# A change to a kernel

A Trainium2 kernel in raw Bass. Each change is traced through the code before it is run; then its result is given, and at the end why.

## The inputs

From the reference program:

~~~python
D_MODEL = 1024
BATCH = 1
SEQ = 1024
DEPTH = 2
N_MIXERS = 2
N_ATTN_LAYERS = (DEPTH + 1) // 2
N_POOL_LAYERS = DEPTH // 2
N_HEADS = 8
HEAD_DIM = D_MODEL // (2 * N_HEADS)
V_DIM = 2 * HEAD_DIM
QK_WIDTH = 2 * N_HEADS * HEAD_DIM
ROT_DIM = HEAD_DIM // 4
ROPE_THETA = 500000.0
Q_BLOCK = 128
SUBLN_EPS = 1e-5
POOL_WINDOWS = (2, 4, 8, 16)
N_POOL_GROUPS = len(POOL_WINDOWS)
POOL_GROUP_DIM = D_MODEL // N_POOL_GROUPS
N_GROUPS = 4
EXPERTS_PER_GROUP = 8
N_EXPERTS = N_GROUPS * EXPERTS_PER_GROUP
TOP_K = 2
D_EXPERT = D_MODEL // 2
MOE_BLOCK = 128
ROUTER_BIAS_SCALE = 0.01
DEEPNORM_ALPHA = (2 * DEPTH) ** 0.25
DEEPNORM_BETA = (8 * DEPTH) ** -0.25
LN_EPS = 1e-5
CHUNK = 64
EPS = 1e-6
ROPE_THETA_2 = 10000.0
RET_HEADS = 4
RET_HEAD_DIM = 64
RET_WIDTH = RET_HEADS * RET_HEAD_DIM
MLA_HEADS = 8
MLA_NOPE = 64
MLA_ROPE = 32
MLA_V = 64
MLA_WIDTH = MLA_HEADS * MLA_V
MLA_Q_RANK = 256
MLA_KV_RANK = 128
GLA_HEADS = 4
GLA_DK = 32
GLA_DV = 64
GLA_KWIDTH = GLA_HEADS * GLA_DK
def setup_inputs(seed=0):
    out = dict(first_inputs(seed))
    for name, value in second_inputs(seed + 1).items():
        if name != "x":
            out[name + "_2"] = value
    return out
def setup_inputs(seed=0):
    import zlib
    import numpy as np
    out = dict(_drawn_inputs(seed))
    spreads = {}
    factors = {'attn_lk1': 3.566,
     'attn_lq2': 4.2,
     'attn_sub_g': 4.379,
     'pool_scale': 6.112,
     'moe_b_grp_router': 6.973,
     'moe_b_exp_router': 5.045,
     'norm_w_2': 6.9,
     'ada_b_2': 2.87,
     'mla_q_norm_2': 8.0,
     'w_uq_2': 2.723,
     'mla_kv_norm_2': 8.0,
     'gla_b_g2_2': 8.0,
     'gla_norm_2': 8.0,
     'final_norm_2': 2.874}
    for name, (base, spread) in spreads.items():
        noise = np.random.default_rng([zlib.crc32(name.encode()), seed]).standard_normal(out[name].shape)
        drawn = base * np.exp(spread * noise) if base else spread * noise
        out[name] = jnp.asarray(drawn.astype(out[name].dtype))
    for name, factor in factors.items():
        out[name] = (out[name] * factor).astype(out[name].dtype)
    return out
~~~

## The kernel

This version passes the check below. Parts that the changes do not touch are left out, as marked.

~~~python
import math
from contextlib import ExitStack
import numpy as np
import concourse.bass as bass
from concourse import mybir
F32 = mybir.dt.float32
F32R = mybir.dt.float32r
I32 = mybir.dt.int32
ALU = mybir.AluOpType
ACT = mybir.ActivationFunctionType
AX = mybir.AxisListType
P = 128
SEQ = 1024
D = 1024
TILES = SEQ // P
KC = D // P
HALF = 512
HEADS = 8
HD = 64
VD = 2 * HD
QKV = 3 * D
ROT = HD // 4
LAMBDA_INIT = 0.8 - 0.6 * math.exp(0.0)
# ... lines 24 to 29 left out
DE = D // 2
OVER = 2 * SEQ // P
BLOCKS = EXPERTS + OVER
# ... lines 33 to 35 left out
RH, RD = 4, 64
MH, NOPE, ROPE_D, MV = 8, 64, 32, 64
MQ = NOPE + ROPE_D
# ... lines 39 to 41 left out
COLS = {}
# ... lines 43 to 47 left out
IN_COLS = _at
# ... lines 49 to 69 left out
    scale = RD ** -0.5
# ... lines 71 to 84 left out
class Phase:
# ... lines 86 to 91 left out
    def sb(self, name, shape, dt=F32):
        return self.stack.enter_context(self.nc.sbuf_tensor(f"{self.name}_{name}", shape, dt))
    def ps(self, name, shape):
        return self.stack.enter_context(self.nc.psum_tensor(f"{self.name}_{name}", shape, F32))
    def sem(self, name):
        s = self.nc.alloc_semaphore(f"{self.name}_{name}")
        self.sems.append(s)
        return s
# ... lines 100 to 104 left out
class Chain:
    def __init__(self, eng, sem, base=0):
        self.eng, self.sem, self.base, self.n = eng, sem, base, 0
    def __call__(self, ins):
        self.n += 1
        ins.then_inc(self.sem, 1)
        return ins
    def wait(self):
        self.eng.wait_ge(self.sem, self.base + self.n)
# ... lines 114 to 120 left out
        self.K, self.positions, self.tabs = K, positions, tabs
# ... lines 122 to 126 left out
        self.p_in, self.own, self.r_ready, self.t_ready, self.t_stored = (
            ph.sem(n) for n in ("p_in", "ang_own", "rest_ready", "tabs_ready", "tabs_stored"))
# ... lines 129 to 136 left out
        ch = Chain(dve, self.own)
        pf, ang, kf, ki = self.pf, self.ang, self.kf, self.ki
        shape = [P, TILES, RD // 2]
# ... lines 140 to 146 left out
        for n, turn in enumerate((0.25, 0.0)):
# ... lines 148 to 162 left out
    def store(self, sp):
        sp.wait_ge(self.t_ready, 1)
        sp.dma_start(self.tabs, self.t[:, :, :, :]).then_inc(self.t_stored, 16)
        sp.wait_ge(self.t_stored, 16)
# ... lines 167 to 177 left out
        self.c_in, self.b_in, self.nw_in, self.cleared, self.c_act, self.taken, self.scaled, self.step, self.m_ready, self.m_done, self.m_stored = (
            ph.sem(n) for n in ("c_in", "b_in", "nw_in", "cleared", "c_act", "ada_taken", "ada_scaled", "ada_step", "mod_ready", "mod_done", "mod_stored"))
# ... lines 180 to 231 left out
    def store(self, sp):
        sp.wait_ge(self.m_done, 2 * NCHUNK)
        sp.dma_start(self.mods.rearrange("(o l) a n -> o l a n", o=1), self.rows[0:1, :, :, :]).then_inc(self.m_stored, 16)
        sp.wait_ge(self.m_stored, 16)
# ... lines 236 to 243 left out
        self.src, self.raw = src, raw
# ... lines 245 to 253 left out
    def split_hi(self, act, ks=range(KC)):
# ... lines 255 to 258 left out
    def split_lo(self, dve, ks=range(KC)):
# ... lines 260 to 262 left out
    def wait(self, eng):
        eng.wait_ge(self.lo_ready, KC)
    def columns(self, cols, ks=range(KC)):
# ... lines 266 to 271 left out
        last = nc.tensor.matmul(acc, a[1][k], b[0][k], start=False, stop=(stop and k == n - 1))
    return last
def phase_qkv(nc, K, x, w_qkv, qkv, y=None, positions=None, tabs=None):
    SLOTS = 4
    HH = HALF // HD
    with Phase(nc, "qkv") as ph:
# ... lines 278 to 284 left out
        tp = ph.ps("tp", [P, 2, 4, P])
# ... lines 286 to 290 left out
        stored = [ph.sem(f"stored{u}") for u in range(SLOTS)]
# ... lines 292 to 300 left out
        with nc.Block() as block:
# ... lines 302 to 342 left out
            def _(pool):
                pool.memset(zero[:, :], 0.0).then_inc(zero_set, 1)
            @block.tensor
            def _(pe):
                def transposes(i):
                    pe.wait_ge(x_in[i % 2], 16 * (i // 2) + 16)
                    for b in range(2):
                        pe.wait_ge(x_lo, 2 * i + b + 1)
                        for k in range(4):
                            last = nc.tensor.transpose(tp[:, b, k, :], xin[:, i % 2, (4 * b + k) * P:(4 * b + k + 1) * P], K["ident"])
                        last.then_inc(tp_ready, 1)
                def chunk(s, u):
                    pe.wait_ge(w_lo, KC * s + KC)
                    for t in range(TILES):
# ... lines 357 to 361 left out
                        cols = slice(t * P, (t + 1) * P)
# ... lines 363 to 367 left out
            def _(act):
# ... lines 369 to 371 left out
                def x_his(i):
                    for b in range(2):
                        act.wait_ge(tp_ready, 2 * i + b + 1)
                        part_hi(act, xh[:, 4 * b:4 * b + 4, i * P:(i + 1) * P], tp[:, b, :, :]).then_inc(x_hi, 1)
# ... lines 376 to 378 left out
                def chunk(s, u):
                    first = isinstance(s, int) and s == 0
                    for t in range(TILES):
# ... lines 382 to 385 left out
                        act.copy(row[:, t % SLOTS, :], acc[:, t % SLOTS, :]).then_inc(acc_done, 1)
# ... lines 387 to 395 left out
            def _(dve):
# ... lines 397 to 399 left out
                def x_los(i):
                    for b in range(2):
                        dve.wait_ge(x_hi, 2 * i + b + 1)
                        part = (slice(None), slice(4 * b, 4 * b + 4), slice(i * P, (i + 1) * P))
                        part_lo(dve, xl[part], tp[:, b, :, :], xh[part]).then_inc(x_lo, 1)
# ... lines 405 to 407 left out
                def chunk(s, u):
                    rotated = not (isinstance(s, int) and s in (0, NCHUNK - 1))
                    for t in range(TILES):
# ... lines 411 to 413 left out
                        if rotated:
# ... lines 415 to 426 left out
                            ch(dve.tensor_tensor(r1, t1[:, 0], t1[:, 1], ALU.subtract))
# ... lines 428 to 432 left out
                            w_los(s + 1, 1 - u, t)
                x_los(0)
                for k in range(KC):
                    w_los(0, 0, k)
# ... lines 437 to 443 stand in the diff
    QK_AT = (2, 3, 4, 5)
    G = len(QK_AT) + sum(groups)
    QK_LAST = sum(groups[:QK_AT[-1] + 1]) + len(QK_AT)
    PSLOTS = 4
    diff = maps == 2
    NORM_AT = 3
    def score_banks(u):
        if u // maps < TILES // 2:
# ... lines 452 to 459 left out
    with Phase(nc, name) as ph:
        qs, ks, vs = ph.sb("q", [P, TILES, dq]), ph.sb("k", [P, TILES, dq]), ph.sb("v", [P, 2, TILES, dv])
        qT, kT = ph.sb("qT", [dq, 2, SEQ]), ph.sb("kT", [dq, 2, SEQ])
        prob = ph.sb("prob", [P, PSLOTS, maps, SEQ])
        aT = ph.sb("aT", [P, TILES, P])
        o_sb = ph.sb("o", [P, 2, TILES, dv])
        mx, bias, total, inv = (ph.sb(n, [P, U]) for n in ("mx", "bias", "total", "inv"))
        s_ps = ph.ps("s", [P, 2 * SEQ])
        tp = ph.ps("tp", [P, 2, 4, P])
        o_ps = ph.ps("o_ps", [P, 2, HALF])
        qk_in, tp_ready, tp_copied, s_ready, exp_done, bias_ready, a_ready, o_ready, o_done, own = (
            ph.sem(n) for n in ("qk_in", "tp_ready", "tp_copied", "s_ready", "exp_done", "bias_ready",
                                "a_ready", "o_ready", "o_done", "own"))
        v_in, stored = ([ph.sem(f"{n}{b}") for b in range(2)] for n in ("v_in", "stored"))
        m = Modulation(ph, *modulation) if modulation else None
        if diff:
            lq = ph.sb("lq", [P, 4, HD])
            lt = ph.sb("lt", [P, 2, HD])
            ls = ph.sb("ls", [P, 4])
# ... lines 479 to 482 left out
            l_in, l_sum, l_exp, ms_ready, norm_own, pool_own, normed = (
                ph.sem(n) for n in ("l_in", "l_sum", "l_exp", "ms_ready", "norm_own", "pool_own", "normed"))
        def scores_of(u):
            first_bank = score_banks(u)[0][0]
            return s_ps[:, first_bank * HALF:first_bank * HALF + (u // maps + 1) * P]
        banks = [s_ps[:, n * HALF:(n + 1) * HALF] for n in range(4)]
        with nc.Block() as block:
            @block.sync
            def _(sp):
                def load_qk(h):
                    sp.dma_start(qs[:, :, :], q(h)).then_inc(qk_in, 16)
                    sp.dma_start(ks[:, :, :], k(h)).then_inc(qk_in, 16)
                def load_v(h, b):
                    sp.dma_start(vs[:, b, :, :], v(h)).then_inc(v_in[b], 16)
                def store(h, b):
                    if diff:
                        sp.wait_ge(normed, h + 1)
                    else:
                        sp.wait_ge(o_done, TILES * h + TILES + 2)
                    settle(sp)
                    sp.dma_start(out(h), o_sb[:, b, :, :]).then_inc(stored[b], 16)
# ... lines 504 to 515 left out
                def turn(h, b):
                    sp.wait_ge(tp_ready, 4 + G * h + QK_LAST)
                    load_qk(h + 2)
                    if m:
                        m.load(sp, h + 1)
                    sp.wait_ge(o_ready, TILES * h + TILES)
                    load_v(h + 2, b)
                    store(h, b)
# ... lines 524 to 542 left out
                        last = nc.tensor.transpose(tp[0:piece.shape[-1], parity, n, :], piece, K["ident"])
                    last.then_inc(tp_ready, 1)
                def scores(h, b, i):
                    n = (i + 1) * P
                    for mp in range(maps):
                        u = i * maps + mp
                        pe.wait_ge(exp_done, U * h + score_banks(u)[1] + 3)
                        dst = scores_of(u)
                        for c in range(0, n, HALF):
                            w = min(HALF, n - c)
                            last = nc.tensor.matmul(dst[:, c:c + w], qT[mp * dk:(mp + 1) * dk, b, i * P:(i + 1) * P],
                                                    kT[mp * dk:(mp + 1) * dk, b, c:c + w], start=True, stop=True)
                        last.then_inc(s_ready, 1)
# ... lines 556 to 640 left out
            def _(dve):
# ... lines 642 to 668 left out
                def combine(ch, h, i):
# ... lines 670 to 673 left out
                    if diff:
                        p0, p1 = (prob[:, i % PSLOTS, mp, 0:n] for mp in range(2))
# ... lines 676 to 681 left out
                def evacuate(ch, h, b, turn, i):
                    dve.wait_ge(o_ready, TILES * h + i + 1)
                    if i == 0:
                        dve.wait_ge(stored[b], 16 * turn + 16)
                    if diff:
                        dve.tensor_copy(o_sb[:, b, i, :], o_ps[:, i % 2, 0:dv]).then_inc(o_done, 1)
                    else:
                        ch.wait()
                        dve.tensor_scalar(o_sb[:, b, i, :], o_ps[:, i % 2, 0:dv], inv[:, i:i + 1], None,
                                          ALU.mult).then_inc(o_done, 1)
                def norm(h, b):
                    ch = Chain(dve, norm_own, 2 * h)
                    dve.wait_ge(o_done, TILES * h + TILES + 2)
# ... lines 695 to 700 left out
                    dve.tensor_scalar(ms[:, :], ms[:, :], 1.0 / dv, LN_EPS, ALU.mult, ALU.add).then_inc(ms_ready, 1)
# ... lines 702 to 704 left out
                before = ch.n
# ... lines 706 to 731 left out
            if diff:
                @block.gpsimd
                def _(pool):
# ... lines 735 to 738 left out
                    def head(h, b, turn, first, last):
# ... lines 740 to 742 left out
                        ch = Chain(pool, pool_own, 2 * h + 1)
                        pool.wait_ge(ms_ready, h + 1)
                        ch(pool.tensor_tensor(rstd[:, :], ms[:, :], half[:, :], ALU.pow))
                        ch.wait()
                        o = o_sb[:, b, :, :]
                        ch(pool.tensor_tensor(o, o, rstd[:, :].unsqueeze(2).to_broadcast([P, TILES, dv]), ALU.mult))
# ... lines 749 to 754 stand in the diff
    held = stack.enter_context(nc.sbuf_tensor("constants", [P, width], F32))
    K, at = {}, 0
    for name, a in parts.items():
        K[name] = held[:, at:at + a.shape[1]]
        at += a.shape[1]
    SETTLED.append(nc.alloc_semaphore("settled"))
    with Phase(nc, "load") as ph:
        loaded = ph.sem("loaded")
        with nc.Block() as block:
            @block.sync
            def _(sp):
                sp.dma_start(held[:, :], consts).then_inc(loaded, 16)
                sp.wait_ge(loaded, 16)
    body(K)
# ... lines 769 to 775 stand in the diff
    ch.wait()
    dve.wait_ge(rstd_ready, i + 2)
    dve.scalar_tensor_tensor(out[:, :], out[:, :], rstd[:, 0:1], gb[:, 1, :], ALU.mult, ALU.add).then_inc(h_ready, 1)
def layer_norm_steps(dve, ch, r, stats, mv, ms_ready):
    for c in range(2):
        ch(dve.bn_stats(stats[:, c, :], r[:, c * HALF:(c + 1) * HALF]))
# ... lines 782 to 786 left out
def phase_out_norm(nc, K, name, mix, w_out, h_in, g, b, w_gr, b_gr, w_er, b_er, h_out, logits, weights=None):
    NL = GROUPS + EXPERTS
    with Phase(nc, name) as ph:
# ... lines 790 to 798 left out
        tp = ph.ps("tp", [P, 2, 4, P])
        acc = ph.ps("acc", [P, 2, HALF])
        lg = ph.ps("lg", [P, 1, HALF])
        small_in, x_in, res_in, tp_ready, x_hi, x_lo, hT_ready, acc_ready, r_ready = (ph.sem(n) for n in (
            "small_in", "x_in", "res_in", "tp_ready", "x_hi", "x_lo", "hT_ready", "acc_ready", "r_ready"))
        ms_ready, rstd_ready, h_ready, lg_ready, lg_done, stored, own = (ph.sem(n) for n in (
            "ms_ready", "rstd_ready", "h_ready", "lg_ready", "lg_done", "stored", "own"))
        with nc.Block() as block:
            @block.sync
            def _(sp):
                sp.dma_start(xin[:, :], mix[0:P, :]).then_inc(x_in, 16)
# ... lines 810 to 812 left out
                for n, row in enumerate((g, b)):
                    sp.dma_start(gb[:, n, :], row.partition_broadcast(P)).then_inc(small_in, 16)
                sp.dma_start(wr[:, :, 0:GROUPS], w_gr.rearrange("(k p) n -> p k n", p=P)).then_inc(small_in, 16)
                sp.dma_start(wr[:, :, GROUPS:NL], w_er.rearrange("(k p) n -> p k n", p=P)).then_inc(small_in, 16)
                sp.dma_start(br[:, 0:GROUPS], b_gr.partition_broadcast(P)).then_inc(small_in, 16)
                sp.dma_start(br[:, GROUPS:NL], b_er.partition_broadcast(P)).then_inc(small_in, 16)
                def turn(i, transposed):
                    sp.wait_ge(tp_ready, transposed)
                    sp.dma_start(xin[:, :], rows(mix, i + 1)).then_inc(x_in, 16)
                    sp.wait_ge(r_ready, 2 * i + 4)
                    sp.dma_start(res[:, :], rows(h_in, i + 1)).then_inc(res_in, 16)
                    sp.wait_ge(h_ready, i + 1)
                    sp.dma_start(rows(h_out, i), hn[:, :]).then_inc(stored, 16)
# ... lines 826 to 844 left out
                            last = nc.tensor.transpose(tp[:, bnk, k, :], xin[:, (4 * bnk + k) * P:(4 * bnk + k + 1) * P], K["ident"])
# ... lines 846 to 852 left out
                            last = nc.tensor.transpose(tp[:, bnk, k, :], hn[:, (4 * bnk + k) * P:(4 * bnk + k + 1) * P], K["ident"])
# ... lines 854 to 940 left out
            def _(pool):
                pool.memset(half[:, :], -0.5).then_inc(rstd_ready, 1)
                pool.wait_ge(rstd_ready, 1)
                with pool.Fori(0, TILES) as i:
                    pool.wait_ge(ms_ready, i + 1)
                    pool.tensor_tensor(rstd[:, :], mv[:, 1:2], half[:, :], ALU.pow).then_inc(rstd_ready, 1)
# ... lines 947 to 956 left out
        em, em2, M1, M2, M, S, R, Q, q1, Dst, tmp = (t3(n) for n in (
            "em", "em2", "M1", "M2", "M", "S", "R", "Q", "q1", "Dst", "tmp"))
# ... lines 959 to 972 left out
        own, m_ready, ranked, exp_in, exp_out, ab_ready, tok_ready = (ph.sem(n) for n in (
            "own", "m_ready", "ranked", "exp_in", "exp_out", "ab_ready", "tok_ready"))
        with nc.Block() as block:
            @block.scalar
            def _(act):
                act.wait_ge(exp_in, 1)
                act.activation(ge[:, :, :], ge[:, :, :], ACT.Exp).then_inc(exp_out, 1)
                act.wait_ge(exp_in, 2)
                act.activation(ex[:, :], ex[:, :], ACT.Exp).then_inc(exp_out, 1)
            @block.tensor
            def _(pe):
                pe.wait_ge(m_ready, 1)
                nc.tensor.matmul(pr[:, :, :], K["before"], M[:, :, :], start=True, stop=False)
                nc.tensor.matmul(pr[:, :, :], ones[:, :], S[:, :, :], start=False, stop=True)
                nc.tensor.matmul(pc[:, :], ones[:, :], S8[:, :], start=True, stop=True).then_inc(ranked, 1)
                pe.wait_ge(ab_ready, 1)
                for t in range(T):
                    for c in range(2):
                        last = nc.tensor.matmul(pt[:, :], A[:, t, c, :], B[:, t, c, :], start=(t + c == 0),
                                                stop=(t == T - 1 and c == 1))
                last.then_inc(tok_ready, 1)
# ... lines 994 to 1097 left out
class ExpertWeights(Phase):
    NAMES = ("gate", "up", "down")
    PIECES = 4
# ... lines 1101 to 1109 left out
        src = self.sources[n][e:e + 1, :, :] if isinstance(e, int) else self.sources[n][bass.ds(e, 1), :, :]
        rows_ = src.shape[-2] // self.PIECES
        width = KC * DE // self.PIECES
# ... lines 1113 to 1117 left out
def phase_experts(nc, K, name, h, weights, tok_i, blk_i, pairs_i, y):
    FC = DE // P
    PIECES = weights.PIECES
# ... lines 1121 to 1129 left out
        tp = ph.ps("tp", [P, 2, 4, P])
# ... lines 1131 to 1138 left out
        x_in, stored = ([ph.sem(f"{n}{u}") for u in range(2)] for n in ("x_in", "stored"))
# ... lines 1140 to 1188 left out
                            last = nc.tensor.transpose(tp[:, bnk, k, :], xg[:, u, (4 * bnk + k) * P:(4 * bnk + k + 1) * P], K["ident"])
# ... lines 1190 to 1202 left out
                        last = nc.tensor.transpose(hp[:, k, :], hh[:, k * P:(k + 1) * P], K["ident"])
# ... lines 1204 to 1257 left out
                def store(b, u):
                    act.wait_ge(y_done, 2 * b + 4)
                    settle(act)
                    act.dma_start(y[bass.ds(b * P, P), :], ysb[:, u, :]).then_inc(stored[u], 16)
# ... lines 1262 to 1343 left out
        small_in, idx_ready, scaled, used, ms_ready, rstd_ready, h_ready, own, norm_own = (
            ph.sem(n) for n in ("small_in", "idx_ready", "scaled", "used", "ms_ready", "rstd_ready", "h_ready", "own", "norm_own"))
        h_in, y_in, stored = ([ph.sem(f"{n}{u}") for u in range(2)] for n in ("h_in", "y_in", "stored"))
        PAIRS = TILES // 2
# ... lines 1348 to 1352 left out
                def store(i, u):
                    sp.wait_ge(h_ready, i + 1)
                    sp.dma_start(rows(out, i), hn[:, u, :]).then_inc(stored[u], 16)
# ... lines 1356 to 1395 left out
            def _(act):
                with act.Fori(0, PAIRS) as p:
                    for u in range(2):
                        i = 2 * p + u
                        act.wait_ge(h_in[u], 16 * p + 16)
                        act.activation(hin[:, u, :], hin[:, u, :], ACT.Copy, scale=ALPHA).then_inc(scaled, 1)
# ... lines 1402 to 1443 left out
        lsb = ph.sb("ls", [P, D])
# ... lines 1445 to 1451 left out
        tp = ph.ps("tp", [P, 2, 4, P])
# ... lines 1453 to 1455 left out
        w_in_s, small_in, tp_ready, tp_copied, u_ready, u_copied, p_ready, y_ready, y_done, stored, own, padded = (
            ph.sem(n) for n in ("w_in", "small_in", "tp_ready", "tp_copied", "u_ready", "u_copied", "p_ready",
                                "y_ready", "y_done", "stored", "own", "padded"))
# ... lines 1459 to 1482 left out
                            last = nc.tensor.transpose(tp[:, b, k, :], xin[:, i % XB, (4 * b + k) * P:(4 * b + k + 1) * P], K["ident"])
# ... lines 1484 to 1494 left out
                def outputs(g):
                    pe.wait_ge(p_ready, CG * (g + 1))
                    for t in range(TILES):
                        if t % 2 == 0:
                            pe.wait_ge(y_done, TILES // 2 * g + t // 2 + 1)
                        for k in range(CG):
                            last = nc.tensor.matmul(yp[:, t // 2 % 2, t % 2 * PG:(t % 2 + 1) * PG], pT[:, k, t * P:(t + 1) * P],
                                                    wg[:, g, k, :], start=(k == 0), stop=(k == CG - 1))
                        if t % 2:
                            last.then_inc(y_ready, 1)
# ... lines 1505 to 1549 left out
                def outputs(g):
                    if g > 0:
                        dve.wait_ge(stored, 16 * g)
                    for t in range(0, TILES, 2):
                        dve.wait_ge(y_ready, TILES // 2 * g + t // 2 + 1)
                        dve.tensor_tensor(ysb[:, t:t + 2, :], yp[:, t // 2 % 2, :].rearrange("p (a c) -> p a c", a=2),
                                          lsb[:, g * PG:(g + 1) * PG].unsqueeze(1).to_broadcast([P, 2, PG]), ALU.mult).then_inc(y_done, 1)
# ... lines 1557 to 1564 left out
def phase_project(nc, K, name, x, w_in, q_norm, w_uq, kv_norm, w_ukv, mod, tabs, proj, mq, mk, mkv):
    PIECES = [(COLS["mz"][0], COLS["mz"][1]), (COLS["mq"][0], COLS["mkr"][1]), (COLS["rq"][0], COLS["rk"][1]),
# ... lines 1567 to 1572 left out
    with Phase(nc, name) as ph:
# ... lines 1574 to 1582 left out
        ks = ph.sb("ks", [P, 4, 16])
# ... lines 1584 to 1589 left out
        tp = ph.ps("tp", [P, 2, 4, P])
        acc = ph.ps("acc", [P, AB, HALF])
        lt = ph.ps("lt", [P, 4, P])
# ... lines 1593 to 1601 left out
        stored = [ph.sem(f"stored{u}") for u in range(SLOTS)]
# ... lines 1603 to 1608 left out
        with nc.Block() as block:
# ... lines 1610 to 1648 left out
            def _(pool):
                ch = Chain(pool, pool_own)
                ch(pool.memset(half[:, :], -0.5))
                ch.wait()
                for i in range(TILES):
                    pool.wait_ge(x_sq, i + 1)
                    ch(pool.tensor_scalar(ms_x[:, i:i + 1], ss[:, i:i + 1], 1.0 / D, RMS_EPS, ALU.mult, ALU.add))
                    ch.wait()
                    pool.tensor_tensor(rstd[:, i:i + 1], ms_x[:, i:i + 1], half[:, 0:1], ALU.pow).then_inc(x_pow, 1)
                for i in range(TILES):
                    pool.wait_ge(ms_ready, i + 1)
                    pool.tensor_tensor(lr[:, :], ms[:, :], half[:, 0:2], ALU.pow).then_inc(lr_ready, 1)
            @block.tensor
            def _(pe):
                def transposes(i):
                    pe.wait_ge(h_ready, i + 1)
                    for b in range(2):
                        pe.wait_ge(h_lo, 2 * i + b + 1)
                        for k in range(4):
                            last = nc.tensor.transpose(tp[:, b, k, :], h[:, i % 2, (4 * b + k) * P:(4 * b + k + 1) * P], K["ident"])
                        last.then_inc(tp_ready, 1)
# ... lines 1670 to 1672 left out
                        last = nc.tensor.transpose(lt[:, k, :], lat[:, j % 2, k * P:(k + 1) * P], K["ident"])
# ... lines 1674 to 1755 left out
            def _(dve):
# ... lines 1757 to 1763 left out
                def h_los(i):
                    for b in range(2):
                        dve.wait_ge(h_hi, 2 * i + b + 1)
                        part = (slice(None), slice(4 * b, 4 * b + 4), slice(i * P, (i + 1) * P))
# ... lines 1768 to 1827 left out
                for s, t, n in steps:
# ... lines 1829 to 1838 left out
                    dve.sem_inc(row_done, 1)
                    if s + 1 < NP:
                        for k in split_turn(t):
                            w_los(s + 1, k)
# ... lines 1843 to 1853 stand in the diff
        w = ph.sb("w", [P, KC, D])
        g2 = ph.sb("g2", [GRANK, P])
        bg = ph.sb("bg", [P, 1])
        gn = ph.sb("gn", [P, GDV])
        gate = ph.sb("gate", [P, D])
        row = ph.sb("row", [P, IN_COLS])
        vv = ph.sb("vv", [P, 2, 256])
        mo = ph.sb("mo", [P, MH * MV])
# ... lines 1862 to 1887 left out
        S = {n: ph.sem(n) for n in (
# ... lines 1889 to 1895 left out
        with nc.Block() as block:
            @block.sync
            def _(sp):
                def load_row(i):
                    sp.dma_start(row[:, :], rows(proj, i)).then_inc(S["row_in"], 16)
                def load_values(i):
                    r = rows(proj, i)
                    for n, c in enumerate(("rv", "gv")):
                        sp.dma_start(vv[:, n, :], r[:, COLS[c][0]:COLS[c][1]]).then_inc(S["v_in"], 16)
                    sp.dma_start(mo[:, :], rows(mla_o, i)).then_inc(S["v_in"], 16)
                def store(i):
                    sp.wait_ge(S["xn_ready"], i + 1)
                    sp.dma_start(rows(out, i), xn[:, :]).then_inc(S["stored"], 16)
                def turn(i):
                    sp.wait_ge(S["zg_ready"], i + 1)
                    sp.wait_ge(S["rs_ready"], i + 1)
                    load_row(i + 1)
                    sp.wait_ge(S["mix_ready"], i + 1)
                    load_values(i + 1)
# ... lines 1915 to 2091 left out
                act.sem_inc(S["stored"], 16)
# ... lines 2093 to 2104 left out
            def _(dve):
# ... lines 2106 to 2135 left out
                def tile(i, finished=None):
                    ch = Chain(dve, S["own"], n_tile * i + 1)
# ... lines 2138 to 2167 left out
                    dve.sem_inc(S["q_ready"], 1)
# ... lines 2169 to 2190 left out
                    dve.sem_inc(S["s_ready"], 1)
                    dve.wait_ge(S["o_ready"], i + 1)
# ... lines 2193 to 2224 left out
def program(nc, A, consts, out):
    def scratch(name, *shape):
        return nc.dram_tensor(f"scratch_{name}", shape, F32, kind="Internal").ap()
    qkv, mix, y = scratch("qkv", SEQ, QKV), scratch("mix", SEQ, D), scratch("y", BLOCKS * P, D)
    h = [scratch(f"h{n}", SEQ, D) for n in range(4)]
    proj, mla_o, x1 = scratch("proj", SEQ, IN_COLS), scratch("mla_o", SEQ, MH * MV), scratch("x1", SEQ, D)
    mods, tabs = scratch("mods", 2, 3, D), scratch("tabs", P, 2, TILES, RD // 2)
    mq, mk, mkv = scratch("mq", SEQ, MH * MQ), scratch("mk", SEQ, MH * MQ), scratch("mkv", SEQ, MH * (NOPE + MV))
    with ExitStack() as stack:
        def held(name, shape, dt=F32):
# ... lines 2235 to 2240 stand in the diff
            with ExpertWeights(nc, f"weights{l}", A["moe_w_gate"][l], A["moe_w_up"][l], A["moe_w_down"][l]) as weights:
                phase_out_norm(nc, K, f"out{l}", mix, mix_w, h_in, A["ln_g"][l, 0:1, :], A["ln_b"][l, 0:1, :],
                               A["moe_w_grp_router"][l], A["moe_b_grp_router"][r, :], A["moe_w_exp_router"][l],
# ... lines 2244 to 2246 left out
            phase_combine(nc, K, f"combine{l}", h_mid, y, gates, dest_i, A["ln_g"][l, 1:2, :], A["ln_b"][l, 1:2, :], h_out)
        def body(K):
            x = A["x"][0]
            phase_qkv(nc, K, x, A["attn_w_qkv"][0], qkv, y, A["positions_2"], tabs)
            diff_attention(nc, K, qkv, [A[f"attn_{n}"] for n in ("lq1", "lk1", "lq2", "lk2")], A["attn_sub_g"], mix,
                           (A["c_2"], A["ada_w_2"], A["ada_b_2"], A["norm_w_2"], mods))
            moe_layer(K, 0, A["attn_w_o"][0], x, h[0], h[1])
            phase_pool(nc, K, h[1], A["pool_w_in"][0], A["pool_w_grp"][0], A["pool_scale"], A["inverse_counts"], mix)
            moe_layer(K, 1, A["pool_w_out"][0], h[1], h[2], h[3])
            src = h[3]
            for l in range(2):
                r = slice(l, l + 1)
# ... lines 2259 to 2265 stand in the diff
                src = x1
        with_constants(nc, stack, consts, body)
_INS = ["x", "attn_w_qkv", "attn_w_o", "attn_lq1", "attn_lk1", "attn_lq2", "attn_lk2", "attn_sub_g", "pool_w_in",
# ... lines 2269 to 2290 left out
~~~

## The check

Each version is built for the chip and then run in the instruction-level simulator with its race detector on. The run must end, and the outputs must be finite and agree with the reference within bounds. A version can fail by a data race, a semaphore race, a deadlock, NaN or inf, wrong values, a read of memory that it has not written, or a refusal by the build. The simulator fills memory that was never written with NaN and refuses most reads of bytes that still belong to an earlier tile.

## Change 1, to the kernel above

~~~diff
--- before.py
+++ after.py
@@ -437,7 +437,7 @@
                 each_chunk(dve, chunk)
 def transpose_banks(n):
     return (n + 3) // 4
-def phase_attention(nc, K, name, q, k, v, out, maps, dk, dv, mask, scale, lam_parts=None, sub_g=None, modulation=None):
+def phase_steps(nc, K, name, q, k, v, out, maps, dk, dv, mask, scale, lam_parts=None, sub_g=None, modulation=None):
     dq = maps * dk
     U = TILES * maps
     groups = [transpose_banks(i + 1) for i in range(TILES)]
@@ -749,6 +749,293 @@
                         ch.wait()
                         pool.tensor_tensor(o, o, gsub[:, :].unsqueeze(1).to_broadcast([P, TILES, dv]), ALU.mult).then_inc(normed, 1)
                     each_head(pool, head)
+def phase_attention(nc, K, name, q, k, v, out, maps, dk, dv, mask, scale, totals, lam_parts=None):
+    PAIRS = TILES // 2
+    N = HEADS * PAIRS
+    EXPS = 2 * maps
+    BIASES = maps + 1
+    dq = maps * dk
+    diff = maps == 2
+    B0, B1, SM = 0, 4, 8
+    def tiles_of(n):
+        i = n % PAIRS
+        return TILES - 1 - i, i
+    def turned(n):
+        j, h = (n + 5) % 4, (n + 5) // 4
+        return ("k", "k", "q", "q")[j], j % 2, h
+    with Phase(nc, name) as ph:
+        qs, ks, vs = ph.sb("q", [P, TILES, dq]), ph.sb("k", [P, TILES, dq]), ph.sb("v", [P, 2, TILES, dv])
+        qT, kT = ph.sb("qT", [dq, 2, SEQ]), ph.sb("kT", [dq, 2, SEQ])
+        wide, narrow = ph.sb("wide", [P, 2, maps, SEQ]), ph.sb("narrow", [P, 2, maps, HALF])
+        aT = ph.sb("aT", [P, 12, P])
+        o_sb = ph.sb("o", [P, 2, TILES, dv])
+        bias = ph.sb("bias", [P, 2, EXPS])
+        ratio = ph.sb("ratio", [P, 2, 2])
+        identr, maskr = ph.sb("identr", [P, P], F32R), ph.sb("maskr", [P, P], F32R)
+        s_ps = ph.ps("s", [P, 6 * HALF])
+        tp = ph.ps("tp", [P, 4, P])
+        o_ps = ph.ps("o_ps", [P, 2, 2, HALF // 4])
+        (k_in, q_in, k_ready, k_copied, q_ready, q_copied, t_ready, t_copied, s_ready, bias_ready, exp_done, a_ready,
+         o_ready, o_done, own, masks_ready) = (ph.sem(n) for n in (
+            "k_in", "q_in", "k_ready", "k_copied", "q_ready", "q_copied", "t_ready", "t_copied", "s_ready", "bias_ready",
+            "exp_done", "a_ready", "o_ready", "o_done", "own", "masks_ready"))
+        v_in, stored = ([ph.sem(f"{n}{b}") for b in range(2)] for n in ("v_in", "stored"))
+        if diff:
+            lq = ph.sb("lq", [P, 4, HD])
+            lt = ph.sb("lt", [P, 2, HD])
+            ls = ph.sb("ls", [P, 4])
+            nlam = ph.sb("nlam", [P, 1])
+            l_in, l_sum, l_exp = (ph.sem(n) for n in ("l_in", "l_sum", "l_exp"))
+        def scores_of(n, part, mp):
+            at = (mp * 2 + (4 - mp) * part if diff else n % 2 * 3 + 2 * part) * HALF
+            return s_ps[:, at:at + (tiles_of(n)[part] + 1) * P]
+        def prob_of(n, part, mp):
+            return (wide, narrow)[part][:, n % 2, mp, 0:(tiles_of(n)[part] + 1) * P]
+        def pair(ap, n):
+            i = n % PAIRS
+            return ap[:, i:TILES - i:TILES - 1 - 2 * i]
+        with nc.Block() as block:
+            @block.sync
+            def _(sp):
+                def load_k(h):
+                    sp.dma_start(ks[:, :, :], k(h)).then_inc(k_in, 16)
+                def load_q(h):
+                    sp.dma_start(qs[:, :, :], q(h)).then_inc(q_in, 16)
+                def load_v(h):
+                    sp.dma_start(vs[:, h % 2, :, :], v(h)).then_inc(v_in[h % 2], 16)
+                def store(h):
+                    sp.wait_ge(o_done, PAIRS * h + PAIRS)
+                    sp.dma_start(out(h), o_sb[:, h % 2, :, :]).then_inc(stored[h % 2], 16)
+                load_k(0)
+                load_q(0)
+                load_v(0)
+                if diff:
+                    for n, part in enumerate(lam_parts):
+                        sp.dma_start(lq[:, n, :], part.partition_broadcast(P)).then_inc(l_in, 16)
+                sp.wait_ge(k_ready, 2)
+                load_k(1)
+                sp.wait_ge(q_ready, 2)
+                load_q(1)
+                load_v(1)
+                for h in range(HEADS):
+                    if h + 2 < HEADS:
+                        sp.wait_ge(k_ready, 2 * h + 4)
+                        load_k(h + 2)
+                    if h > 0:
+                        store(h - 1)
+                        if h + 1 < HEADS:
+                            load_v(h + 1)
+                    if h + 2 < HEADS:
+                        sp.wait_ge(q_ready, 2 * h + 4)
+                        load_q(h + 2)
+                store(HEADS - 1)
+                for b in range(2):
+                    sp.wait_ge(stored[b], 16 * HEADS // 2)
+            @block.tensor
+            def _(pe):
+                def transposes(pieces, ready):
+                    for n, piece in enumerate(pieces):
+                        last = nc.tensor.transpose(tp[0:piece.shape[-1], n, :], piece, K["ident"])
+                    last.then_inc(ready, 1)
+                def turn(what, part, h):
+                    if what == "k":
+                        pe.wait_ge(k_in, 16 * h + 16)
+                        transposes([ks[:, 4 * part + t, :] for t in range(4)], k_ready)
+                    else:
+                        pe.wait_ge(q_in, 16 * h + 16)
+                        transposes([qs[:, 4 * part + t, :] for t in range(4)], q_ready)
+                def scores(n):
+                    h = n // PAIRS
+                    if n % PAIRS == 0:
+                        pe.wait_ge(k_copied, 2 * h + 2)
+                        pe.wait_ge(q_copied, 2 * h + 2)
+                    before = n - 1 if diff else n - 2
+                    for part, i in enumerate(tiles_of(n)):
+                        if before >= 0:
+                            pe.wait_ge(exp_done, EXPS * before + maps * (part + 1))
+                        cols = (i + 1) * P
+                        for c in range(0, cols, HALF):
+                            w = min(HALF, cols - c)
+                            for mp in range(maps):
+                                rows_ = slice(mp * dk, (mp + 1) * dk)
+                                nc.tensor.matmul(scores_of(n, part, mp)[:, c:c + w], qT[rows_, h % 2, i * P:(i + 1) * P],
+                                                 kT[rows_, h % 2, c:c + w], start=True, stop=(c + w < cols))
+                        for mp in range(maps):
+                            last = nc.tensor.matmul(scores_of(n, part, mp)[:, cols - P:cols], identr[:, :], maskr[:, :],
+                                                    start=False, stop=True)
+                        last.then_inc(s_ready, 1)
+                def blocks(n, part, js):
+                    return [prob_of(n, part, 0)[:, j * P:(j + 1) * P] for j in js]
+                def a_wait(n, part):
+                    if diff:
+                        pe.wait_ge(a_ready, 2 * n + part + 1)
+                    else:
+                        pe.wait_ge(exp_done, EXPS * n + part + 1)
+                def outputs(n, part, js, at):
+                    last_j = tiles_of(n)[part]
+                    for j in js:
+                        mm = nc.tensor.matmul(o_ps[:, n % 2, 1 - part, 0:dv], aT[:, at + j, :], vs[:, n // PAIRS % 2, j, :],
+                                              start=(j == 0), stop=(j == last_j))
+                    return mm
+                def narrow_outputs(n):
+                    pe.wait_ge(t_copied, 3 * n + 3)
+                    outputs(n, 1, range(n % PAIRS + 1), SM).then_inc(o_ready, 1)
+                turn("k", 0, 0)
+                pe.wait_ge(k_copied, 1)
+                turn("k", 1, 0)
+                pe.wait_ge(k_copied, 2)
+                turn("q", 0, 0)
+                pe.wait_ge(q_copied, 1)
+                turn("q", 1, 0)
+                pe.wait_ge(masks_ready, 2)
+                scores(0)
+                turn("k", 0, 1)
+                for n in range(N):
+                    h, i = divmod(n, PAIRS)
+                    if n + 1 < N:
+                        scores(n + 1)
+                    a_wait(n, 0)
+                    if n > 0:
+                        pe.wait_ge(t_copied, 3 * n)
+                    else:
+                        pe.wait_ge(k_copied, 3)
+                    transposes(blocks(n, 0, range(4)), t_ready)
+                    if n > 0:
+                        narrow_outputs(n - 1)
+                    pe.wait_ge(t_copied, 3 * n + 1)
+                    transposes(blocks(n, 0, range(4, TILES - i)), t_ready)
+                    if i == 0:
+                        pe.wait_ge(v_in[h % 2], 16 * (h // 2) + 16)
+                    if n >= 2:
+                        pe.wait_ge(o_done, n - 1)
+                    outputs(n, 0, range(4), B0)
+                    pe.wait_ge(t_copied, 3 * n + 2)
+                    what, part, ahead = turned(n)
+                    if ahead < HEADS:
+                        turn(what, part, ahead)
+                    outputs(n, 0, range(4, TILES - i), B0)
+                    a_wait(n, 1)
+                    if ahead < HEADS:
+                        pe.wait_ge(k_copied if what == "k" else q_copied, 2 * ahead + part + 1)
+                    transposes(blocks(n, 1, range(i + 1)), t_ready)
+                narrow_outputs(N - 1)
+            @block.scalar
+            def _(act):
+                act.copy(identr[:, :], K["ident"]).then_inc(masks_ready, 1)
+                act.copy(maskr[:, :], mask).then_inc(masks_ready, 1)
+                def copy_k(part, h):
+                    act.wait_ge(k_ready, 2 * h + part + 1)
+                    act.copy(kT[:, h % 2, part * HALF:(part + 1) * HALF].rearrange("p (n c) -> p n c", n=4),
+                             tp[0:dq, :, :]).then_inc(k_copied, 1)
+                def copy_t(n, g, at, count):
+                    act.wait_ge(t_ready, 3 * n + g + 1)
+                    act.copy(aT[:, at:at + count, :], tp[:, 0:count, :]).then_inc(t_copied, 1)
+                def exp(n, part, mp):
+                    act.wait_ge(bias_ready, BIASES * n + (part * maps + 1 if part else mp + 1))
+                    h, t = n // PAIRS, tiles_of(n)[part]
+                    act.activation(prob_of(n, part, mp), scores_of(n, part, mp), ACT.Exp,
+                                   bias=bias[:, n % 2, part * maps + mp:part * maps + mp + 1], scale=1.0,
+                                   accum_out=totals[:, h, mp, t:t + 1]).then_inc(exp_done, 1)
+                def evacuate(n):
+                    act.wait_ge(o_ready, n + 1)
+                    h = n // PAIRS
+                    if n % PAIRS == 0 and h >= 2:
+                        act.wait_ge(stored[h % 2], 16 * (h // 2))
+                    act.copy(pair(o_sb[:, h % 2, :, :], n), o_ps[:, n % 2, :, 0:dv]).then_inc(o_done, 1)
+                copy_k(0, 0)
+                copy_k(1, 0)
+                for part in range(2):
+                    for mp in range(maps):
+                        exp(0, part, mp)
+                copy_k(0, 1)
+                if diff:
+                    act.wait_ge(l_sum, 1)
+                    act.activation(ls[:, 2:4], ls[:, 0:2], ACT.Exp).then_inc(l_exp, 1)
+                for n in range(N):
+                    i = n % PAIRS
+                    ahead = n + 1 < N
+                    copy_t(n, 0, B0, 4)
+                    if ahead:
+                        exp(n + 1, 0, 0)
+                    copy_t(n, 1, B1, 4 - i)
+                    if ahead and diff:
+                        exp(n + 1, 0, 1)
+                    what, part, h = turned(n)
+                    if what == "k" and h < HEADS:
+                        copy_k(part, h)
+                    copy_t(n, 2, SM, i + 1)
+                    if ahead:
+                        for mp in range(maps):
+                            exp(n + 1, 1, mp)
+                    if diff and n > 0:
+                        evacuate(n - 1)
+                if diff:
+                    evacuate(N - 1)
+            @block.vector
+            def _(dve):
+                ch = Chain(dve, own)
+                def copy_q(part, h):
+                    dve.wait_ge(q_ready, 2 * h + part + 1)
+                    dve.tensor_scalar(qT[:, h % 2, part * HALF:(part + 1) * HALF].rearrange("p (n c) -> p n c", n=4),
+                                      tp[0:dq, :, :], scale, None, ALU.mult).then_inc(q_copied, 1)
+                def maxima(n):
+                    dve.wait_ge(s_ready, 2 * n + 1)
+                    for mp in range(maps):
+                        dve.tensor_reduce(bias[:, n % 2, mp:mp + 1], scores_of(n, 0, mp), AX.X, ALU.max,
+                                          negate=True).then_inc(bias_ready, 1)
+                    dve.wait_ge(s_ready, 2 * n + 2)
+                    if diff:
+                        src = s_ps[:, 4 * HALF:].rearrange("p (m c) -> p m c", m=2)[:, :, 0:(tiles_of(n)[1] + 1) * P]
+                    else:
+                        src = scores_of(n, 1, 0)
+                    dve.tensor_reduce(bias[:, n % 2, maps:2 * maps], src, AX.X, ALU.max, negate=True).then_inc(bias_ready, 1)
+                def combine(n, part):
+                    h, t = n // PAIRS, tiles_of(n)[part]
+                    r = ratio[:, n % 2, part:part + 1]
+                    dve.wait_ge(exp_done, EXPS * n + maps * (part + 1))
+                    ch(dve.reciprocal(r, totals[:, h, 1, t:t + 1]))
+                    ch.wait()
+                    ch(dve.scalar_tensor_tensor(r, r, nlam[:, 0:1], totals[:, h, 0, t:t + 1], ALU.mult, ALU.mult))
+                    ch.wait()
+                    p0, p1 = prob_of(n, part, 0), prob_of(n, part, 1)
+                    dve.scalar_tensor_tensor(p0, p1, r, p0, ALU.mult, ALU.add).then_inc(a_ready, 1)
+                def scaled_out(n):
+                    dve.wait_ge(o_ready, n + 1)
+                    h = n // PAIRS
+                    if n % PAIRS == 0 and h >= 2:
+                        dve.wait_ge(stored[h % 2], 16 * (h // 2))
+                    r = ratio[:, n % 2, :]
+                    ch(dve.reciprocal(r, pair(totals[:, h, 0, :], n)))
+                    ch.wait()
+                    dve.tensor_tensor(pair(o_sb[:, h % 2, :, :], n), o_ps[:, n % 2, :, 0:dv],
+                                      r.unsqueeze(2).to_broadcast([P, 2, dv]), ALU.mult).then_inc(o_done, 1)
+                copy_q(0, 0)
+                copy_q(1, 0)
+                maxima(0)
+                if diff:
+                    dve.wait_ge(l_in, 16 * 4)
+                    ch(dve.tensor_tensor(lt[:, 0], lq[:, 0], lq[:, 1], ALU.mult))
+                    ch(dve.tensor_tensor(lt[:, 1], lq[:, 2], lq[:, 3], ALU.mult))
+                    ch.wait()
+                    dve.reduce_sum(ls[:, 0:2], lt[:, :, :], axis=AX.X).then_inc(l_sum, 1)
+                    dve.wait_ge(l_exp, 1)
+                    ch(dve.tensor_tensor(nlam[:, :], ls[:, 3:4], ls[:, 2:3], ALU.subtract))
+                    ch.wait()
+                    ch(dve.tensor_scalar(nlam[:, :], nlam[:, :], -LAMBDA_INIT, None, ALU.add))
+                    ch.wait()
+                for n in range(N):
+                    if diff:
+                        combine(n, 0)
+                        combine(n, 1)
+                    if n + 1 < N:
+                        maxima(n + 1)
+                    what, part, h = turned(n)
+                    if what == "q" and h < HEADS:
+                        copy_q(part, h)
+                    if not diff and n > 0:
+                        scaled_out(n - 1)
+                if not diff:
+                    scaled_out(N - 1)
 def with_constants(nc, stack, consts, body):
     parts = constant_parts()
     width = sum(a.shape[1] for a in parts.values())
@@ -769,7 +1056,7 @@
 def diff_attention(nc, K, qkv, lam_parts, sub_g, mix, modulation=None):
     def heads(base, width, ap=None):
         return lambda h: (ap if ap is not None else qkv)[:, bass.ds(h * width + base, width)].rearrange("(t p) c -> p t c", p=P)
-    phase_attention(nc, K, "diff", heads(0, VD), heads(D, VD), heads(2 * D, VD), heads(0, VD, mix), 2, HD, VD,
+    phase_steps(nc, K, "diff", heads(0, VD), heads(D, VD), heads(2 * D, VD), heads(0, VD, mix), 2, HD, VD,
                     K["causal"], HD ** -0.5, lam_parts, sub_g, modulation)
 def affine(dve, ch, r, mv, gb, rstd, rstd_ready, i, out, h_ready):
     ch(dve.scalar_tensor_tensor(out[:, :], r[:, :], mv[:, 0:1], gb[:, 0, :], ALU.subtract, ALU.mult))
@@ -1843,11 +2130,11 @@
                     j = latent_tile(s, t)
                     if j is not None:
                         finish_mla(j)
-def mla_attention(nc, K, name, mq, mk, mkv, out):
+def mla_attention(nc, K, name, mq, mk, mkv, out, totals):
     def tiles(ap, base, step, width):
-        return lambda h: ap[:, bass.ds(h * step + base, width)].rearrange("(t p) c -> p t c", p=P)
+        return lambda h: ap[:, h * step + base:h * step + base + width].rearrange("(t p) c -> p t c", p=P)
     phase_attention(nc, K, name, tiles(mq, 0, MQ, MQ), tiles(mk, 0, MQ, MQ), tiles(mkv, NOPE, NOPE + MV, MV),
-                    tiles(out, 0, MV, MV), 1, MQ, MV, K["chunked"], MQ ** -0.5)
+                    tiles(out, 0, MV, MV), 1, MQ, MV, K["chunked"], MQ ** -0.5, totals)
 def phase_mix_out(nc, K, name, proj, mla_o, x, w_g2, b_g2, gla_norm, w_out, mod, final_norm, out):
     final = final_norm is not None
     with Phase(nc, name) as ph:
@@ -2235,6 +2522,7 @@
             return stack.enter_context(nc.sbuf_tensor(name, shape, dt))
         logits = held("logits", [P, TILES, GROUPS + EXPERTS])
         gates, dest_i = held("gates", [P, 2, TILES]), held("dest_i", [P, 2, TILES], I32)
+        totals = held("totals", [P, HEADS, 2, TILES])
         tok_i, blk_i, pairs_i = held("tok_i", [P, BCOLS], I32), held("blk_i", [P, BCOLS], I32), held("pairs_i", [P, 1], I32)
         def moe_layer(K, l, mix_w, h_in, h_mid, h_out):
             r = slice(l, l + 1)
@@ -2259,7 +2547,7 @@
                 mod = mods[l]
                 phase_project(nc, K, f"project{l}", src, A["w_in_2"][l], A["mla_q_norm_2"][r, :], A["w_uq_2"][l],
                               A["mla_kv_norm_2"][r, :], A["w_ukv_2"][l], mod, tabs, proj, mq, mk, mkv)
-                mla_attention(nc, K, f"mla{l}", mq, mk, mkv, mla_o)
+                mla_attention(nc, K, f"mla{l}", mq, mk, mkv, mla_o, totals)
                 phase_mix_out(nc, K, f"mixout{l}", proj, mla_o, src, A["gla_w_g2_2"][l], A["gla_b_g2_2"][r, :],
                               A["gla_norm_2"][r, :], A["w_out_2"][l], mod,
                               A["final_norm_2"].rearrange("(a n) -> a n", a=1) if l == 1 else None, out[0] if l == 1 else x1)
~~~

### Trace

1. The diff, hunk by hunk.
 - The old `phase_attention` becomes `phase_steps`; its body is unchanged.
 - A new `phase_attention` takes `totals`. It has `wide`/`narrow`, `aT` [P,12,P], `bias`, `ratio`, `identr`/`maskr` in F32R, PSUM `s` (6 banks), `tp`, `o_ps`, and 20 semaphores, with static loops.
 - `diff_attention` calls `phase_steps`.
 - `mla_attention` slices with Python integers and passes `totals`.
 - `program` holds `totals` [P,8,2,8], and the call passes it.

2. Which branch runs? The only caller of the new phase is `mla_attention`, with maps=1, dk=96, dv=64. So diff=False, EXPS=2, BIASES=2, PAIRS=4, N=32. The diff branches never trace. The differential layer keeps its old code under the new name, with the same arguments.

3. PSUM size. `s` is 6*512 fp32 = 6 banks, `tp` is 4*128 = 512 fp32 = one bank, and `o_ps` [P,2,2,128] is 512 fp32 = one bank. The total is exactly 8. The per-partition SBUF sum is near 50 KB, and `totals` adds 512 bytes, so space closes.

4. Score regions. `at = (n % 2 * 3 + 2 * part) * HALF`: n=0 takes banks 0-1 and 2; n=1 takes 3-4 and 5. Wide widths are 1024, 896, 768, 640; narrow widths are 128 to 512. For 640, c=0 has w=512 and stop=True, and c=512 has w=128 and stop=False. The mask matmul then hits columns 512:640 with start=False, whose written bits are set. `identr` and `maskr` are written by ACT, and PE waits `masks_ready` 2. The scale sits in `copy_q`, so exp uses 1.0. Reuse is closed by `exp_done` >= 2(n-2)+part+1 for scores(n).

5. Is `bias` overwritten too soon? maxima(n) follows `s_ready` 2n+1, which follows exp of n-2. Exp waits `bias_ready` 2n+1 and 2n+2, and maxima emits two per n. Both agree.

6. The `tp` bank. At n=0 PE waits `k_copied` 3, covering `turn("k", 0, 1)`; that turn itself follows scores(0), which waited `q_copied` 2. At n, the first transposes wait `t_copied` 3n, the second 3n+1, the turn 3n+2, and the narrow ones wait the turn's copy count. turned(0) is ("k",1,1), whose count is 4; turned(1) is ("q",0,1), count 3; turned(3) is ("k",0,2), count 5; turned(31) has h=9 and is skipped on PE, ACT and DVE alike. No copy overlaps a transpose here.

7. SBUF reuse. `aT` B0 is rewritten by copy_t(n,0) after `t_ready` 3n+1, after outputs(n-1,0) in PE order; the Trainium skill's TensorE page says matmuls start and complete in program order. `aT` SM is read by narrow_outputs(n-1) before `t_ready` 3n+3. `wide[n+1]` is rewritten after copy_t(n,0), past the transposes of n-1. kT for head 2 is written at n=3 after scores(4) was issued, and head 0's last scores were scores(3). These close.

8. Loads and stores. load_k(1) waits `k_ready` 2, and load_k(h+2) waits 2h+4, so each k_in count has one DMA in flight. load_v(2) follows store(0), which waits `o_done` 4, after head 0's products. scaled_out(8) waits `stored[0]` 16, and SP finally waits 64 per parity, matching four stores each.

9. Can it stall? In trip n DVE does maxima(n+1), then copy_q, then scaled_out(n-1). PE's outputs(n,0) needs `o_done` n-1, given by scaled_out(n-2) in DVE trip n-1, whose `o_ready` n-1 came in PE trip n-1. ACT's exp(n+1,0) needs maxima(n+1), which needs scores(n+1), issued at the head of PE trip n. At n=31 nothing is ahead; narrow_outputs(31) frees scaled_out(31). No cycle appears.

10. `pair`: i=0 gives 0:8:7, tiles 0 and 7; i=3 gives 3:5:1, tiles 3 and 4. Index 0 is the narrow tile, and o_ps uses `1 - part`, so it matches. `totals` at mp=0 is written by exp for every h,t before its reciprocal, and the mp=1 half is never read. DVE reads only one PSUM tensor per instruction.

11. Do accumulation groups clash in the one `o_ps` bank? narrow_outputs(n-1) finishes before outputs(n,0) begins, and outputs(n,0) finishes before narrow_outputs(n). A start=True clears only written bits of finished groups, so values survive.

12. Is that same bank read while PE writes it? PE in trip n: `outputs(n, 1, range(n % PAIRS + 1), SM).then_inc(o_ready, 1)` for n-1, then transposes, then `if n >= 2: pe.wait_ge(o_done, n - 1)` and outputs(n,0). That wait covers evacuations 0 to n-2 only. DVE's scaled_out(n-1) waits `o_ready` n and reads `o_ps[:, (n-1) % 2, :, 0:dv]`. At n=5: PE needs `o_done` 4 (scaled_out 0..3) and writes columns from 384; scaled_out(4) reads columns from 0 after `o_ready` 5. The columns are disjoint, but the bank and all four quadrants are shared.

13. Does another line order the pair? In trip 5, turned is ("q",0,2), so DVE runs copy_q before scaled_out(4). copy_q waits a transpose that PE issues after outputs(5,0,range(4)). PE goes directly on to outputs(5,0,range(4, 7)). PE's next wait, for `q_copied`, holds only the narrow transposes. Thus scaled_out(4) and those later matmuls have no order. At n=1 no `o_done` wait exists at all, and scaled_out(0) is likewise free against outputs(1,0). The Trainium skill's PSUM page states that a TensorE write and a VectorE read in one bank × quadrant collide even at disjoint columns, with no arbitration.

14. Weighing. Shapes, counts, groups and SBUF reuse close. The double buffer in `o_ps` halves a single bank, and `o_done` permits one evacuation to overlap the next product. That is unordered from the first head on, so a bank conflict is the forecast. What remains uncertain is whether the detector reports disjoint columns of one bank.

Verdict before the run: it fails with a data race (chance of passing: 35 in 100).

### Result

The version failed with a data race.

~~~text
PsumBankConflict: PSUM bank conflict (core 0): DVE READ(mla0_o_ps) and the earlier PE WRITE(mla0_o_ps) both use PSUM bank 7, partitions 0-31, and nothing orders them: the earlier instruction is PE instruction #10309 and engine DVE is only synchronized with PE instructions through #10306.
Prior Instruction I-13781 :  PE Matmult out=[dt.float32@mla0_o_ps_set+384:[[512, 128], [1, 64]]] in=[dt.float32@mla0_v_set+384:[[1024, 128], [1, 64]], dt.float32@mla0_aT_set+768:[[1536, 128], [1, 128]]] start_tensor_calc=False stop_tensor_calc=True tile_size=(128, 128) tile_position=(0, 0) 
Current Instruction I-15292 : DVE TensorTensor wait:S[mla0_own]>=1 out=[dt.float32@mla0_o_set:[[1024, 128], [448, 2], [1, 64]]] in=[dt.float32@mla0_o_ps_set:[[512, 128], [128, 2], [1, 64]], dt.float32@mla0_ratio_set:[[4, 128], [1, 2], [0, 64]]] op=AluOpType.mult  update:S[mla0_o_done]++1
~~~

## Trying a fix

Steps 12 and 13 found this fault. The message is their n=1 case: PE's write at `o_ps` offset 384 is block 6 of `outputs(1, 0, ...)`, #10309; DVE's read at offset 0 with `mla0_own` >= 1 is `scaled_out(0)`, synchronized only through #10306. PE must wait for every earlier evacuation.

~~~diff
--- before.py
+++ after.py
@@ -907,6 +907,6 @@
                     if i == 0:
                         pe.wait_ge(v_in[h % 2], 16 * (h // 2) + 16)
-                    if n >= 2:
-                        pe.wait_ge(o_done, n - 1)
+                    if n > 0:
+                        pe.wait_ge(o_done, n)
                     outputs(n, 0, range(4), B0)
                     pe.wait_ge(t_copied, 3 * n + 2)
@@ -961,4 +961,6 @@
                     if ahead and diff:
                         exp(n + 1, 0, 1)
+                    if diff and n > 0:
+                        evacuate(n - 1)
                     what, part, h = turned(n)
                     if what == "k" and h < HEADS:
@@ -968,6 +970,4 @@
                         for mp in range(maps):
                             exp(n + 1, 1, mp)
-                    if diff and n > 0:
-                        evacuate(n - 1)
                 if diff:
                     evacuate(N - 1)
@@ -1030,9 +1030,9 @@
                     if n + 1 < N:
                         maxima(n + 1)
+                    if not diff and n > 0:
+                        scaled_out(n - 1)
                     what, part, h = turned(n)
                     if what == "q" and h < HEADS:
                         copy_q(part, h)
-                    if not diff and n > 0:
-                        scaled_out(n - 1)
                 if not diff:
                     scaled_out(N - 1)
~~~

With `o_done` >= n, `outputs(n, 0, ...)` starts after all reads of the bank. That wait alone would deadlock at n=1: `copy_q` needs a transpose issued after those products. So `scaled_out(n - 1)` now precedes it, needing only `o_ready` n, which PE gives before its wait, and stores released several trips earlier. The untraced `diff` branch gets the same order. A hidden second fault, in values or another semaphore, is the remaining risk and weighs less. Chance of passing: 82 in 100.

The patched version passed the check.

The pass confirms that the wait and the moved `scaled_out(n - 1)` together leave no unordered access, deadlock or wrong value that the check sees; the patched version was not run on a chip. It cures the fault without surplus order. Given up is the overlap of one evacuation with the next wide product, so the second half of `o_ps` buys nothing now. The `evacuate` hunks sit in a branch that never traces, hence are not proven.

## Why change 1 failed

The rule comes from the Trainium skill's PSUM page: unordered accesses by two engines to one bank and quadrant conflict, even at disjoint columns. In the old phase, `o_ps = ph.ps("o_ps", [P, 2, HALF])` gives each slot its own bank. The page says a chip does not arbitrate: colliding reads mostly come back wrong, and error 1004 is raised, if the accesses overlap in time.

The trace in hindsight. Steps 12 and 13 decided it, down to the n=1 case. Two phrases in step 13 are false. "PE's next wait, for `q_copied`" skips `a_wait(n, 1)`, which comes first: at n=5 it waits `exp_done` 2*5+2=12; this orders nothing against scaled_out(4). "scaled_out(0) is likewise free against outputs(1,0)" is too wide: turned(1) is a q turn, so copy_q(0, 1) orders j=0 to 3 before the read, and only j=4 to 6 are free. Step 14's doubt is settled: the detector does report disjoint columns of one bank. No verdict step rested on left-out lines.

To carry over. When two different engines use one PSUM bank on a common quadrant, as with a double buffer packed into halves of one bank, check that every access by one is ordered with every access by the other, reads against reads included, because the conflict is by bank and quadrant, not by column.
